# A change to a kernel

A Trainium2 kernel in Tile. Each change is traced through the code before it is run; then its result is given, and at the end why.

## The inputs

From the reference program:

~~~python
D_MODEL = 1024
BATCH = 1
SEQ = 256
DEPTH = 1
DEC_BATCH = 1
DEC_SEQ = 2048
PAST_LEN = 128
CONV_WIDTH = D_MODEL // 2
CONV_GROUPS = 8
CONV_TAPS = 3
N_HEADS = 8
QK_NOPE_DIM = 64
QK_ROPE_DIM = 32
V_HEAD_DIM = 64
ATTN_WIDTH = N_HEADS * V_HEAD_DIM
Q_LORA_RANK = 384
KV_LORA_RANK = 256
MIX_WIDTH = CONV_WIDTH + ATTN_WIDTH
ROPE_THETA = 10000.0
Q_BLOCK = 128
NORM_EPS = 1e-6
SPLIT_SIZES = (CONV_WIDTH, CONV_WIDTH, CONV_WIDTH, CONV_WIDTH,
               Q_LORA_RANK, KV_LORA_RANK, QK_ROPE_DIM, ATTN_WIDTH)
IN_WIDTH = 4 * CONV_WIDTH + Q_LORA_RANK + KV_LORA_RANK + QK_ROPE_DIM + ATTN_WIDTH
kernel_name = "hymba_shortconv_mla_sandwich_encoder"
_drawn_inputs = setup_inputs
def setup_inputs(seed: int = 0) -> dict:
    key = jax.random.key(seed)
    ks = jax.random.split(key, 12)
    f32 = jnp.float32
    nrm = lambda k, shp, scale: (jax.random.normal(k, shp, f32) * scale)
    return {
        "x_prompt": nrm(ks[0], (BATCH, SEQ, D_MODEL), 1.0),
        "x_sample": nrm(ks[1], (DEC_BATCH, DEC_SEQ, D_MODEL), 1.0),
        "norm_pre": 1.0 + nrm(ks[2], (DEPTH, D_MODEL), 0.02),
        "w_in": nrm(ks[3], (DEPTH, D_MODEL, IN_WIDTH), D_MODEL ** -0.5),
        "conv_w": nrm(ks[4], (DEPTH, CONV_TAPS, CONV_WIDTH), CONV_TAPS ** -0.5),
        "q_norm": 1.0 + nrm(ks[5], (DEPTH, Q_LORA_RANK), 0.02),
        "w_uq": nrm(ks[6], (DEPTH, Q_LORA_RANK, N_HEADS * (QK_NOPE_DIM + QK_ROPE_DIM)), Q_LORA_RANK ** -0.5),
        "kv_norm": 1.0 + nrm(ks[7], (DEPTH, KV_LORA_RANK), 0.02),
        "w_ukv": nrm(ks[8], (DEPTH, KV_LORA_RANK, N_HEADS * (QK_NOPE_DIM + V_HEAD_DIM)), KV_LORA_RANK ** -0.5),
        "w_out": nrm(ks[9], (DEPTH, MIX_WIDTH, D_MODEL), MIX_WIDTH ** -0.5),
        "norm_post": 1.0 + nrm(ks[10], (DEPTH, D_MODEL), 0.02),
    }
def setup_inputs(seed=0):
    import zlib
    import numpy as np
    out = dict(_drawn_inputs(seed))
    spreads = {}
    factors = {'q_norm': 8.0, 'kv_norm': 8.0, 'norm_post': 4.123}
    for name, (base, spread) in spreads.items():
        noise = np.random.default_rng([zlib.crc32(name.encode()), seed]).standard_normal(out[name].shape)
        drawn = base * np.exp(spread * noise) if base else spread * noise
        out[name] = __import__('jax').numpy.asarray(drawn.astype(out[name].dtype))
    for name, factor in factors.items():
        out[name] = (out[name] * factor).astype(out[name].dtype)
    return out
~~~

## The kernel

This version passes the check below.

~~~python
from contextlib import ExitStack
import numpy as np
import concourse.bass as bass
import concourse.tile as tile
from concourse import mybir
from concourse.masks import make_identity
from concourse._compat import with_exitstack
F32 = mybir.dt.float32
F32R = mybir.dt.float32r
BF16 = mybir.dt.bfloat16
AF = mybir.ActivationFunctionType
ALU = mybir.AluOpType
AX = mybir.AxisListType
PSUM = bass.MemoryType.PSUM
DRAM = bass.MemoryType.DRAM
P = 128
D = 1024
TS = 2048
TP = 256
T = TS + TP
H = 8
NOPE = 64
ROPE = 32
DQK = NOPE + ROPE
DV = 64
QL = 384
KL = 256
LW = QL + KL + ROPE
CW = 512
EPS = 1e-6
CH = 384
NCH = T // CH
HALF = 3 * CH
SWAP = [(i + 16) % 32 for i in range(32)]
SCALE = float(1.0 / np.sqrt(DQK))
class Ctx:
    pass
def f(ap):
    return ap.bitcast(F32)
def split(nc, hi, lo, src):
    nc.scalar.activation(hi, src, AF.Copy)
    nc.vector.tensor_tensor(lo, src, f(hi), op=ALU.subtract)
def mm3(nc, out, terms):
    n = len(terms)
    for i, (sh, sl, mh, ml) in enumerate(terms):
        nc.tensor.matmul(out, sh, mh, start=(i == 0), stop=False)
        nc.tensor.matmul(out, sh, ml, start=False, stop=False)
        nc.tensor.matmul(out, sl, mh, start=False, stop=(i == n - 1))
def rstd(g, pool, ssq, n, name):
    nc = g.nc
    r = pool.tile([P, 1], F32, tag="rstd", bufs=8, name=name)
    nc.gpsimd.tensor_scalar(r, ssq, 1.0 / n, EPS, op0=ALU.mult, op1=ALU.add)
    nc.gpsimd.tensor_tensor(r, r, g.mhalf, op=ALU.pow)
    return r
def phase1(g, x, w_e, w_lat, npre, qn, kvn, convw):
    nc, tc = g.nc, g.tc
    with ExitStack() as ctx:
        pw = ctx.enter_context(tc.tile_pool(name="p1w", bufs=1))
        pb = ctx.enter_context(tc.tile_pool(name="p1b", bufs=2))
        ps = ctx.enter_context(tc.tile_pool(name="p1ps", bufs=2, space=PSUM))
        g_pre = pw.tile([P, D], F32, name="g_pre")
        g_q = pw.tile([P, QL], F32, name="g_q")
        g_kv = pw.tile([P, KL], F32, name="g_kv")
        cw = pw.tile([P, 4, 3], F32, name="cw")
        wl_hi = pw.tile([P, 8, LW], F32R, name="wl_hi")
        wl_lo = pw.tile([P, 8, LW], F32R, name="wl_lo")
        cu = pw.tile([P, HALF + 4], F32, name="cu")
        gt = pw.tile([P, HALF + 1], F32, name="gt")
        carry = pw.tile([P, 4, 3], F32, name="carry")
        hdn = {}
        xns = {}
        stage = {}
        def load_x(i):
            xt = pb.tile([P, D], F32, tag="xt", bufs=2, name=f"xt{i}")
            nc.sync.dma_start(xt, x[i * P : (i + 1) * P, :])
            ssq = pb.tile([P, 1], F32, tag="ssq", bufs=8, name=f"ssq{i}")
            junk = pb.tile([P, D], BF16, tag="junk", bufs=1, name=f"junk{i}")
            nc.scalar.activation(junk, xt, AF.Square, accum_out=ssq)
            r = rstd(g, pb, ssq, D, f"rx{i}")
            nc.vector.scalar_tensor_tensor(xt, xt, r, g_pre, op0=ALU.mult, op1=ALU.mult)
            xns[i] = xt
        def turn_x(i):
            c, t = divmod(i, 3)
            if t == 0:
                hdn[c] = (
                    pb.tile([P, 8, CH], F32R, tag="hdn_hi", bufs=3, name=f"hdn_hi{c}"),
                    pb.tile([P, 8, CH], F32R, tag="hdn_lo", bufs=3, name=f"hdn_lo{c}"),
                )
            hi, lo = hdn[c]
            xt = xns.pop(i)
            for b in range(2):
                tp = ps.tile([P, 4, P], F32, tag="tp", name=f"tp{i}_{b}")
                for k in range(4):
                    kt = 4 * b + k
                    nc.tensor.transpose(tp[:, k, :], xt[:, kt * P : (kt + 1) * P], g.ident)
                dst = (slice(None), slice(4 * b, 4 * b + 4), slice(t * P, (t + 1) * P))
                split(nc, hi[dst], lo[dst], tp)
        def latents(i):
            c, t = divmod(i, 3)
            hi, lo = hdn[c]
            sl = slice(t * P, (t + 1) * P)
            pq = ps.tile([P, QL], F32, tag="mm", bufs=4, name=f"pq{i}")
            pk = ps.tile([P, KL + ROPE], F32, tag="mm", bufs=4, name=f"pk{i}")
            for o, w in ((pq, slice(0, QL)), (pk, slice(QL, LW))):
                mm3(nc, o, [(hi[:, k, sl], lo[:, k, sl], wl_hi[:, k, w], wl_lo[:, k, w]) for k in range(8)])
            sq = pb.tile([P, 2], F32, tag="ssq2", bufs=4, name=f"sq{i}")
            junk = pb.tile([P, D], BF16, tag="junk", bufs=1, name=f"junkl{i}")
            nc.scalar.activation(junk[:, :QL], pq, AF.Square, accum_out=sq[:, 0:1])
            nc.scalar.activation(junk[:, :KL], pk[:, :KL], AF.Square, accum_out=sq[:, 1:2])
            rq = rstd(g, pb, sq[:, 0:1], QL, f"rq{i}")
            rk = rstd(g, pb, sq[:, 1:2], KL, f"rk{i}")
            ln = pb.tile([P, LW], F32, tag="ln", bufs=2, name=f"ln{i}")
            nc.vector.scalar_tensor_tensor(ln[:, :QL], pq, rq, g_q, op0=ALU.mult, op1=ALU.mult)
            nc.vector.scalar_tensor_tensor(ln[:, QL : QL + KL], pk[:, :KL], rk, g_kv, op0=ALU.mult, op1=ALU.mult)
            nc.scalar.activation(ln[:, QL + KL :], pk[:, KL:], AF.Copy)
            return ln
        def turn_latents(i, ln):
            c, t = divmod(i, 3)
            if t == 0:
                stage[c] = (
                    pb.tile([P, 5, CH], F32, tag="lt", bufs=1, name=f"lt{c}"),
                    pb.tile([ROPE, CH], F32, tag="kpt", bufs=1, name=f"kpt{c}"),
                )
            lt, kp = stage[c]
            sl = slice(t * P, (t + 1) * P)
            ta = ps.tile([P, 3, P], F32, tag="tl", name=f"ta{i}")
            tb = ps.tile([P, 3, P], F32, tag="tl", name=f"tb{i}")
            for k in range(5):
                o = ta[:, k, :] if k < 3 else tb[:, k - 3, :]
                nc.tensor.transpose(o, ln[:, k * P : (k + 1) * P], g.ident)
            nc.tensor.transpose(tb[:ROPE, 2, :], ln[:, QL + KL :], g.ident)
            nc.scalar.activation(lt[:, 0:3, sl], ta, AF.Copy)
            nc.vector.tensor_copy(lt[:, 3:5, sl], tb[:, 0:2, :])
            nc.scalar.activation(kp[:, sl], tb[:ROPE, 2, :], AF.Copy)
            if t == 2:
                tok = slice(c * CH, (c + 1) * CH)
                nc.sync.dma_start(g.lat[:, :, tok], lt)
                nc.sync.dma_start(g.kpe[:, tok], kp)
        wq = []
        def load_w(e, ident):
            w = pb.tile([P, 8, P], F32, tag="w32", bufs=2, name=f"w{ident}")
            nc.sync.dma_start(w, w_e[e])
            hi = pb.tile([P, 8, P], F32R, tag="w_hi", bufs=2, name=f"whi{ident}")
            lo = pb.tile([P, 8, P], F32R, tag="w_lo", bufs=2, name=f"wlo{ident}")
            nc.scalar.activation(hi, w, AF.Copy)
            nc.gpsimd.tensor_tensor(lo, w, f(hi), op=ALU.subtract)
            wq.append((hi, lo))
        seq = [(hf, j, e) for hf in range(2) for j in range(5) for e in range(4)]
        def etile(n):
            hf, j, e = seq[n]
            whi, wlo = wq.pop(0)
            base = 0 if hf == 0 else 1
            for ci in range(3):
                c = 3 * hf + ci
                hi, lo = hdn[c]
                o = ps.tile([P, CH], F32, tag="mm", bufs=4, name=f"o{n}_{ci}")
                mm3(nc, o, [(whi[:, k, :], wlo[:, k, :], hi[:, k, :], lo[:, k, :]) for k in range(8)])
                col = 1 + base + ci * CH
                gcol = base + ci * CH
                if j == 4:
                    za = pb.tile([P, CH], F32, tag="t1", bufs=2, name=f"za{n}_{ci}")
                    nc.scalar.activation(za, o, AF.Silu)
                    nc.sync.dma_start(g.gate[e * P : (e + 1) * P, c * CH : (c + 1) * CH], za)
                    continue
                parts = [(0, CH, col)]
                if c == 5:
                    cut = TS - 5 * CH
                    parts = [(0, cut, col), (cut, CH, col + 1)]
                for a, b, at in parts:
                    cs = cu[:, at + a : at + b]
                    if e == 0:
                        nc.scalar.activation(cs, o[:, a:b], AF.Copy)
                    elif e == 1:
                        nc.vector.tensor_tensor(cs, o[:, a:b], cs, op=ALU.mult)
                gs = gt[:, gcol : gcol + CH]
                if e == 2:
                    nc.scalar.activation(gs, o, AF.Copy)
                elif e == 3:
                    z = pb.tile([P, CH], F32, tag="t1", bufs=2, name=f"z{n}_{ci}")
                    nc.scalar.activation(z, o, AF.Silu)
                    nc.gpsimd.tensor_tensor(gs, gs, z, op=ALU.mult)
                    conv(hf, j, ci)
        def edge(hf, j, before):
            if before:
                if hf == 0:
                    nc.gpsimd.memset(cu[:, 0:1], 0.0)
                else:
                    nc.gpsimd.tensor_copy(cu[:, 0:2], carry[:, j, 0:2])
                    nc.gpsimd.tensor_copy(gt[:, 0:1], carry[:, j, 2:3])
                    nc.gpsimd.memset(cu[:, 2 + TS - HALF : 3 + TS - HALF], 0.0)
                    nc.gpsimd.memset(cu[:, HALF + 3 : HALF + 4], 0.0)
            elif hf == 0:
                nc.gpsimd.tensor_copy(carry[:, j, 0:2], cu[:, HALF - 1 : HALF + 1])
                nc.gpsimd.tensor_copy(carry[:, j, 2:3], gt[:, HALF - 1 : HALF])
        def conv(hf, j, ci):
            c = 3 * hf + ci
            lo_t = c * CH - 1 if c else 0
            hi_t = (c + 1) * CH - 1 if c < 5 else T
            spans = [(lo_t, hi_t)]
            if c == 5:
                spans = [(lo_t, TS), (TS, T)]
            y = pb.tile([P, CH + 1], F32, tag="cy", bufs=2, name=f"cy{hf}_{j}_{ci}")
            for a, b in spans:
                base = a - hf * HALF + (1 if hf == 0 else 2) + (1 if a >= TS else 0)
                n = b - a
                ys = y[:, a - lo_t : b - lo_t]
                nc.scalar.activation(ys, cu[:, base - 1 : base - 1 + n], AF.Copy, scale=cw[:, j, 0:1])
                nc.vector.scalar_tensor_tensor(ys, cu[:, base : base + n], cw[:, j, 1:2], ys, op0=ALU.mult, op1=ALU.add)
                nc.vector.scalar_tensor_tensor(ys, cu[:, base + 1 : base + 1 + n], cw[:, j, 2:3], ys, op0=ALU.mult, op1=ALU.add)
                gb = a - hf * HALF + (0 if hf == 0 else 1)
                nc.gpsimd.tensor_tensor(ys, ys, gt[:, gb : gb + n], op=ALU.mult)
            nc.sync.dma_start(g.mix[j * P : (j + 1) * P, lo_t:hi_t], y[:, : hi_t - lo_t])
        load_x_done = 0
        nc.sync.dma_start(g_pre, npre)
        load_x(0)
        for k in range(8):
            wt = pb.tile([P, LW], F32, tag="wl32", bufs=2, name=f"wl{k}")
            nc.sync.dma_start(wt, w_lat[:, k, :])
            nc.vector.tensor_copy(wl_hi[:, k, :], wt)
            nc.gpsimd.tensor_tensor(wl_lo[:, k, :], wt, f(wl_hi[:, k, :]), op=ALU.subtract)
        nc.sync.dma_start(g_q, qn)
        nc.sync.dma_start(g_kv, kvn)
        nc.sync.dma_start(cw, convw)
        n = 0
        for hf in range(2):
            tiles = list(range(9 * hf, 9 * hf + 9))
            if hf == 0:
                turn_x(0)
            pend = None
            for i in tiles:
                if i + 1 < 9 * hf + 9:
                    load_x(i + 1)
                    turn_x(i + 1)
                ln = latents(i)
                if pend is not None:
                    turn_latents(*pend)
                pend = (i, ln)
            load_w(seq[20 * hf][1] * 4 + seq[20 * hf][2], f"{n}")
            for j in range(5):
                if j < 4:
                    edge(hf, j, True)
                for e in range(4):
                    if n + 1 < 20 * (hf + 1):
                        _, j2, e2 = seq[n + 1]
                        load_w(4 * j2 + e2, f"{n + 1}")
                    if pend is not None:
                        etile(n)
                        turn_latents(*pend)
                        pend = None
                    else:
                        etile(n)
                    n += 1
                if j < 4:
                    edge(hf, j, False)
            if hf == 0:
                load_x(9)
                turn_x(9)
def phase2(g, w_uq, w_uk, w_uv, cosT, sinT):
    nc, tc = g.nc, g.tc
    with ExitStack() as ctx:
        pw = ctx.enter_context(tc.tile_pool(name="p2w", bufs=1))
        pb = ctx.enter_context(tc.tile_pool(name="p2b", bufs=2))
        ps = ctx.enter_context(tc.tile_pool(name="p2ps", bufs=6, space=PSUM))
        ws = {}
        for name, src, kt, n in (("uq", w_uq, 3, 768), ("uk", w_uk, 2, 512), ("uv", w_uv, 2, 512)):
            hi = pw.tile([P, kt, n], F32R, name=f"{name}_hi")
            lo = pw.tile([P, kt, n], F32R, name=f"{name}_lo")
            for k in range(kt):
                wt = pb.tile([P, 768], F32, tag="w32", bufs=2, name=f"{name}{k}")
                nc.sync.dma_start(wt[:, :n], src[:, k, :])
                split(nc, hi[:, k, :], lo[:, k, :], wt[:, :n])
            ws[name] = (hi, lo)
        cs = pw.tile([P, TS], F32, name="cs")
        sn = pw.tile([P, TS], F32, name="sn")
        nc.sync.dma_start(cs, cosT)
        nc.sync.dma_start(sn, sinT)
        chunks = [(i * 512, 512) for i in range(4)] + [(TS, TP)]
        def rope(dst, src, sh_src, pos, n, rows, name):
            t = pb.tile([P, 512], F32, tag="rs", bufs=2, name=f"rs_{name}")
            nc.vector.stream_shuffle(t[:rows, :n], sh_src, SWAP)
            nc.gpsimd.tensor_tensor(t[:rows, :n], t[:rows, :n], sn[:rows, pos : pos + n], op=ALU.mult)
            nc.vector.tensor_tensor(dst, src, cs[:rows, pos : pos + n], op=ALU.mult)
            nc.gpsimd.tensor_tensor(dst, dst, t[:rows, :n], op=ALU.add)
        kp = pw.tile([ROPE, T], F32, name="kp")
        kr = pw.tile([ROPE, T], F32, name="kr")
        kh = pw.tile([ROPE, T], F32R, name="kh")
        kl = pw.tile([ROPE, T], F32R, name="kl")
        nc.sync.dma_start(kp, g.kpe)
        for at, n in chunks:
            sl = slice(at, at + n)
            rope(kr[:, sl], kp[:, sl], kp[:, sl], at % TS, n, ROPE, f"k{at}")
        split(nc, kh, kl, kr)
        nc.sync.dma_start(g.kp[0], f(kh))
        nc.sync.dma_start(g.kp[1], f(kl))
        for ci, (at, n) in enumerate(chunks):
            tok = slice(at, at + n)
            lt = pb.tile([P, 5, 512], F32, tag="lt", name=f"lt{ci}")
            lh = pb.tile([P, 5, 512], F32R, tag="lh", name=f"lh{ci}")
            ll = pb.tile([P, 5, 512], F32R, tag="ll", name=f"ll{ci}")
            nc.sync.dma_start(lt[:, :, :n], g.lat[:, :, tok])
            nc.scalar.activation(lh[:, :, :n], lt[:, :, :n], AF.Copy)
            nc.gpsimd.tensor_tensor(ll[:, :, :n], lt[:, :, :n], f(lh[:, :, :n]), op=ALU.subtract)
            def put(o, dst, rows, heads, d0, name):
                sh = pb.tile([P, 512], F32R, tag="sh", bufs=3, name=f"sh_{name}")
                sl = pb.tile([P, 512], F32R, tag="sl", bufs=3, name=f"sl_{name}")
                split(nc, sh[:, :n], sl[:, :n], o)
                for w, s in ((0, sh), (1, sl)):
                    nc.sync.dma_start(dst[w, heads, d0 : d0 + rows, tok], f(s[:, :n]))
            for m in range(6):
                o = ps.tile([P, 512], F32, tag="o", name=f"q{ci}_{m}")
                hi, lo = ws["uq"]
                msl = slice(m * P, (m + 1) * P)
                mm3(nc, o[:, :n], [(hi[:, k, msl], lo[:, k, msl], lh[:, k, :n], ll[:, k, :n]) for k in range(3)])
                if m < 4:
                    put(o[:, :n], g.q, NOPE, slice(2 * m, 2 * m + 2), 0, f"q{ci}_{m}")
                else:
                    r = pb.tile([P, 512], F32, tag="rp", bufs=2, name=f"rp{ci}_{m}")
                    rope(r[:, :n], o[:, :n], o[:, :n], at % TS, n, P, f"q{ci}_{m}")
                    put(r[:, :n], g.q, ROPE, slice(4 * (m - 4), 4 * (m - 4) + 4), NOPE, f"q{ci}_{m}")
            for m in range(4):
                o = ps.tile([P, 512], F32, tag="o", name=f"k{ci}_{m}")
                hi, lo = ws["uk"]
                msl = slice(m * P, (m + 1) * P)
                mm3(nc, o[:, :n], [(hi[:, k, msl], lo[:, k, msl], lh[:, 3 + k, :n], ll[:, 3 + k, :n]) for k in range(2)])
                put(o[:, :n], g.k, NOPE, slice(2 * m, 2 * m + 2), 0, f"k{ci}_{m}")
            for m in range(n // P):
                o = ps.tile([P, 512], F32, tag="o", name=f"v{ci}_{m}")
                hi, lo = ws["uv"]
                msl = slice(m * P, (m + 1) * P)
                mm3(nc, o, [(lh[:, 3 + k, msl], ll[:, 3 + k, msl], hi[:, k, :], lo[:, k, :]) for k in range(2)])
                sv = pb.tile([P, H, 2 * DV], F32R, tag="sv", bufs=2, name=f"sv{ci}_{m}")
                ov = o.rearrange("p (h d) -> p h d", h=H)
                split(nc, sv[:, :, :DV], sv[:, :, DV:], ov)
                nc.sync.dma_start(g.v[at + m * P : at + (m + 1) * P], f(sv))
def phase3(g):
    nc, tc = g.nc, g.tc
    with ExitStack() as ctx:
        ph = ctx.enter_context(tc.tile_pool(name="p3h", bufs=2))
        pb = ctx.enter_context(tc.tile_pool(name="p3b", bufs=2))
        pss = ctx.enter_context(tc.tile_pool(name="p3s", bufs=4, space=PSUM))
        pst = ctx.enter_context(tc.tile_pool(name="p3t", bufs=3, space=PSUM))
        pso = ctx.enter_context(tc.tile_pool(name="p3o", bufs=1, space=PSUM))
        NT = T // P
        def load_head(h):
            t = Ctx()
            t.h = h
            t.q = [ph.tile([DQK, T], F32R, tag=f"q{w}", name=f"q{w}_{h}") for w in range(2)]
            t.k = [ph.tile([DQK, T], F32R, tag=f"k{w}", name=f"k{w}_{h}") for w in range(2)]
            t.v = ph.tile([P, NT, 2 * DV], F32R, tag="v", name=f"v_{h}")
            t.gate = ph.tile([DV, T], F32, tag="gate", bufs=1, name=f"gate_{h}")
            for w in range(2):
                nc.sync.dma_start(f(t.k[w][:NOPE]), g.k[w, h])
                nc.sync.dma_start(f(t.k[w][NOPE:]), g.kp[w])
                nc.sync.dma_start(f(t.q[w]), g.q[w, h])
            nc.sync.dma_start(f(t.v), g.v[:, h, :].rearrange("(n p) d -> p n d", p=P))
            nc.sync.dma_start(t.gate, g.gate[h * DV : (h + 1) * DV, :])
            return t
        units = []
        for h in range(H):
            for u in range(TS // P):
                units.append((h, u * P, 0, TS))
            for u in range(TP // P):
                units.append((h, TS + u * P, TS, TP))
        heads = {}
        probs = {}
        turned = {}
        cur = {}
        def score_quarter(n, b):
            h, q0, k0, nk = units[n]
            t = heads[h]
            qs = slice(q0, q0 + P)
            if b == 0:
                mx = pb.tile([P, 4], F32, tag="mx", bufs=4, name=f"mx{n}")
                cur[n] = (mx, [])
            mx, tiles = cur[n]
            w = min(512, nk)
            tiles.append(pss.tile([P, 512], F32, tag="s", name=f"s{n}_{b}"))
            s = tiles[-1][:, :w]
            ks = slice(k0 + b * w, k0 + (b + 1) * w)
            mm3(nc, s, [(t.q[0][:, qs], t.q[1][:, qs], t.k[0][:, ks], t.k[1][:, ks])])
            nc.vector.reduce_max(mx[:, b : b + 1], s, axis=AX.X)
            if b == quarters(n) - 1:
                sm = pb.tile([P, 12], F32, tag="sm", bufs=4, name=f"sm{n}")
                nc.vector.tensor_scalar(sm[:, 0 : b + 1], mx[:, 0 : b + 1], -SCALE, None, op0=ALU.mult, op1=ALU.min, accum_out=sm[:, 4:5])
                probs[n] = pb.tile([P, TS], F32, tag="p", bufs=3, name=f"p{n}")
                cur[n] = (sm, tiles)
        def exponent(n, b):
            h, q0, k0, nk = units[n]
            sm, tiles = cur[n]
            nq = quarters(n)
            w = min(512, nk)
            p = probs[n]
            nc.scalar.activation(p[:, b * w : (b + 1) * w], tiles[b][:, :w], AF.Exp, bias=sm[:, 4:5], scale=SCALE, accum_out=sm[:, 5 + b : 6 + b])
            if b < nq - 1:
                return
            del cur[n]
            def normal():
                if nq > 1:
                    nc.vector.tensor_reduce(sm[:, 9:10], sm[:, 5 : 5 + nq], axis=AX.X, op=ALU.add)
                nc.vector.reciprocal(sm[:, 10:11], sm[:, 9:10] if nq > 1 else sm[:, 5:6])
                for a in range(0, nk, 1024):
                    ws = slice(a, min(a + 1024, nk))
                    nc.gpsimd.tensor_scalar(p[:, ws], p[:, ws], sm[:, 10:11], 1.0, op0=ALU.mult, op1=ALU.mult)
            later.append((2, normal))
        def turn_quarter(n, b):
            h, q0, k0, nk = units[n]
            u = n % 2
            kts = min(4, nk // P)
            if u == 0:
                turned[n, b] = [
                    pb.tile([P, 4, 2 * P], F32R, tag=f"pt{w}", bufs=7, name=f"pt{w}_{n}_{b}") for w in range(2)
                ]
            hi, lo = turned[n - u, b]
            tp = pst.tile([P, 4, P], F32, tag="t", name=f"t{n}_{b}")
            p = probs[n]
            for k in range(kts):
                nc.tensor.transpose(tp[:, k, :], p[:, (4 * b + k) * P : (4 * b + k + 1) * P], g.ident)
            dst = (slice(None), slice(0, kts), slice(u * P, (u + 1) * P))
            nc.scalar.activation(hi[dst], tp[:, :kts, :], AF.Copy)
            return lambda: nc.vector.tensor_tensor(lo[dst], tp[:, :kts, :], f(hi[dst]), op=ALU.subtract)
        acc = {}
        later = []
        def values(n, b):
            h, q0, k0, nk = units[n]
            t = heads[h]
            nq = max(1, nk // 512)
            kts = min(4, nk // P)
            if b == 0:
                acc[n] = pso.tile([P, 2 * P], F32, tag="o", name=f"o{n}")
            o = acc[n]
            for k in range(kts):
                vt = t.v[:, k0 // P + 4 * b + k, :]
                for w in range(2):
                    nc.tensor.matmul(o, vt, turned[n, b][w][:, k, :], start=(b == 0 and k == 0 and w == 0), stop=(b == nq - 1 and k == kts - 1 and w == 1))
            del turned[n, b]
            if b == nq - 1:
                return finish(n)
        def finish(n):
            h, q0, k0, nk = units[n]
            t = heads[h]
            o = acc.pop(n)
            top = pb.tile([DV, 2 * P], F32, tag="top", bufs=2, name=f"top{n}")
            nc.scalar.activation(top, o[DV:, :], AF.Copy)
            def rest():
                res = pb.tile([DV, 2 * P], F32, tag="res", bufs=2, name=f"res{n}")
                nc.vector.tensor_tensor(res, o[:DV, :], top, op=ALU.add)
                nc.gpsimd.tensor_tensor(res, res, t.gate[:, q0 : q0 + 2 * P], op=ALU.mult)
                nc.sync.dma_start(g.mix[CW + h * DV : CW + (h + 1) * DV, q0 : q0 + 2 * P], res)
            later.append((1, rest))
        def quarters(n):
            return max(1, units[n][3] // 512)
        heads[0] = load_head(0)
        NU = len(units)
        ctx.enter_context(tc.manual_schedule(engines={mybir.EngineType.PE, mybir.EngineType.DVE, mybir.EngineType.Activation}))
        for n in range(NU + 6):
            if n < NU and n % 18 == 4 and units[n][0] + 1 < H:
                heads[units[n][0] + 1] = load_head(units[n][0] + 1)
            t = n - 2
            v0 = t - 1 if t % 2 else t - 2
            todo, later[:] = list(later), []
            nq = quarters(n) if n < NU else 0
            ns = quarters(t) if 0 <= t < NU else 0
            def due(at):
                for a, fn in todo:
                    if a == at:
                        fn()
            vq = []
            if 0 <= v0 < NU:
                m = quarters(v0)
                vq = list(range(m // 2) if t % 2 else range(m // 2, m))
            lows = []
            if nq:
                score_quarter(n, 0)
            due(1)
            if ns:
                lows.append(turn_quarter(t, 0))
            if nq > 1:
                score_quarter(n, 1)
            due(2)
            for b in range(2, nq):
                score_quarter(n, b)
            for b in range(1, 4):
                if b < ns:
                    lows.append(turn_quarter(t, b))
                while lows:
                    lows.pop(0)()
                if b >= 2 and vq:
                    values(v0, vq.pop(0))
                if b - 1 < nq:
                    exponent(n, b - 1)
            for b in range(3, nq):
                exponent(n, b)
def phase4(g, x, w_out, npost, y):
    nc, tc = g.nc, g.tc
    with ExitStack() as ctx:
        pw = ctx.enter_context(tc.tile_pool(name="p4w", bufs=1))
        pb = ctx.enter_context(tc.tile_pool(name="p4b", bufs=2))
        ps = ctx.enter_context(tc.tile_pool(name="p4ps", bufs=4, space=PSUM))
        hi = pw.tile([P, 8, D], F32R, name="wo_hi")
        lo = pw.tile([P, 8, D], F32R, name="wo_lo")
        for k in range(8):
            wt = pb.tile([P, D], F32, tag="w32", bufs=3, name=f"wo{k}")
            nc.sync.dma_start(wt, w_out[:, k, :])
            split(nc, hi[:, k, :], lo[:, k, :], wt)
        g_post = pw.tile([P, D], F32, name="g_post")
        nc.sync.dma_start(g_post, npost)
        mix = g.mix.rearrange("(k p) t -> p k t", p=P)
        for i in range(T // P):
            sl = slice(i * P, (i + 1) * P)
            m = pb.tile([P, 8, P], F32, tag="m", bufs=3, name=f"m{i}")
            mh = pb.tile([P, 8, P], F32R, tag="mh", name=f"mh{i}")
            ml = pb.tile([P, 8, P], F32R, tag="ml", name=f"ml{i}")
            xt = pb.tile([P, D], F32, tag="xt", bufs=3, name=f"xr{i}")
            nc.sync.dma_start(m, mix[:, :, sl])
            nc.sync.dma_start(xt, x[sl, :])
            nc.scalar.activation(mh, m, AF.Copy)
            nc.gpsimd.tensor_tensor(ml, m, f(mh), op=ALU.subtract)
            o = ps.tile([P, D], F32, tag="o", name=f"o{i}")
            for b in range(2):
                w = slice(b * 512, (b + 1) * 512)
                mm3(nc, o[:, w], [(mh[:, k, :], ml[:, k, :], hi[:, k, w], lo[:, k, w]) for k in range(8)])
            ssq = pb.tile([P, 1], F32, tag="ssq", bufs=4, name=f"ssqo{i}")
            junk = pb.tile([P, D], BF16, tag="junk", bufs=1, name=f"junko{i}")
            nc.scalar.activation(junk, o, AF.Square, accum_out=ssq)
            r = rstd(g, pb, ssq, D, f"ro{i}")
            yt = pb.tile([P, D], F32, tag="yt", name=f"yt{i}")
            nc.vector.scalar_tensor_tensor(yt, o, r, g_post, op0=ALU.mult, op1=ALU.mult)
            nc.vector.tensor_tensor(yt, yt, xt, op=ALU.add)
            nc.sync.dma_start(y[sl, :], yt)
@with_exitstack
def tile_encoder(ctx, tc, x, w_e, w_lat, w_uq, w_uk, w_uv, w_out, convw, npre, qn, kvn, npost, cosT, sinT, y, debug=None):
    nc = tc.nc
    g = Ctx()
    g.nc, g.tc = nc, tc
    dram = ctx.enter_context(tc.tile_pool(name="scratch", bufs=1, space=DRAM))
    cpool = ctx.enter_context(tc.tile_pool(name="const", bufs=1))
    g.lat = dram.tile([P, 5, T], F32, name="lat_s")
    g.kpe = dram.tile([ROPE, T], F32, name="kpe_s")
    g.gate = dram.tile([CW, T], F32, name="gate_s")
    g.mix = dram.tile([D, T], F32, name="mix_s")
    g.q = dram.tile([2, H, DQK, T], F32, name="q_s")
    g.k = dram.tile([2, H, NOPE, T], F32, name="k_s")
    g.kp = dram.tile([2, ROPE, T], F32, name="kp_s")
    g.v = dram.tile([T, H, 2 * DV], F32, name="v_s")
    g.ident = cpool.tile([P, P], F32, name="ident")
    make_identity(nc, g.ident)
    g.mhalf = cpool.tile([P, 1], F32, name="mhalf")
    nc.gpsimd.memset(g.mhalf, -0.5)
    stop = debug[0] if debug else 4
    phase1(g, x, w_e, w_lat, npre, qn, kvn, convw)
    if stop >= 2:
        phase2(g, w_uq, w_uk, w_uv, cosT, sinT)
    if stop >= 3:
        phase3(g)
    if stop >= 4:
        phase4(g, x, w_out, npost, y)
    if debug:
        for name, ap in debug[1].items():
            n = min(ap.shape[0], getattr(g, name).shape[0])
            nc.sync.dma_start(ap[:n], getattr(g, name)[:n])
def _layout(i):
    c = np.ascontiguousarray
    w = {}
    w["x"] = np.concatenate([i["x_sample"][0], i["x_prompt"][0]], axis=0)
    w_in = i["w_in"][0].reshape(8, P, -1).transpose(1, 0, 2)
    starts = [s * CW + j * P for j in range(4) for s in (0, 2, 1, 3)]
    starts += [2720 + j * P for j in range(4)]
    w["w_e"] = c(np.stack([w_in[:, :, s : s + P] for s in starts]))
    w["w_lat"] = c(w_in[:, :, 2048:2720])
    uq = i["w_uq"][0].reshape(3, P, H, DQK)
    uq = np.concatenate([uq[..., :NOPE].reshape(3, P, -1), uq[..., NOPE:].reshape(3, P, -1)], axis=2)
    w["w_uq"] = c(uq.transpose(1, 0, 2))
    ukv = i["w_ukv"][0].reshape(2, P, H, NOPE + DV)
    w["w_uk"] = c(ukv[..., :NOPE].reshape(2, P, -1).transpose(1, 0, 2))
    w["w_uv"] = c(ukv[..., NOPE:].reshape(2, P, -1).transpose(1, 0, 2))
    w["w_out"] = c(i["w_out"][0].reshape(8, P, D).transpose(1, 0, 2))
    w["convw"] = c(i["conv_w"][0].reshape(3, 4, P).transpose(2, 1, 0))
    for n, s in (("npre", "norm_pre"), ("qn", "q_norm"), ("kvn", "kv_norm"), ("npost", "norm_post")):
        w[n] = c(np.broadcast_to(i[s][0], (P, i[s].shape[1])))
    f32 = np.float32
    freqs = f32(1.0) / (f32(10000.0) ** (np.arange(0, ROPE, 2, dtype=f32) / f32(ROPE)))
    ang = np.arange(TS, dtype=f32)[None, :] * freqs[:, None]
    cos, sin = np.cos(ang), np.sin(ang)
    w["cosT"] = c(np.tile(cos, (8, 1)))
    w["sinT"] = c(np.tile(np.concatenate([-sin, sin], axis=0), (4, 1)))
    return w
def kernel(**inputs):
    import concourse.bacc as _bacc
    from concourse.bass_utils import run_bass_kernel_spmd as _run
    nc = _bacc.Bacc("TRN2", target_bir_lowering=False, num_devices=1)
    arrays, args = {}, []
    for name, a in _layout({k: np.asarray(v) for k, v in inputs.items()}).items():
        arrays[f"in_{name}_dram"] = a
        args.append(nc.dram_tensor(f"in_{name}_dram", a.shape, mybir.dt.from_np(a.dtype), kind="ExternalInput").ap())
    args.append(nc.dram_tensor("out_0_dram", (T, D), F32, kind="ExternalOutput").ap())
    with tile.TileContext(nc) as tc:
        tile_encoder(tc, *args)
    r = _run(nc, [arrays], core_ids=[0])
    y = r.results[0]["out_0_dram"]
    return y[TS:][None].copy(), y[:TS][None].copy()
~~~

## The check

Each version is built for the chip and then run in the instruction-level simulator with its race detector on. The run must end, and the outputs must be finite and agree with the reference within bounds. A version can fail by a data race, a semaphore race, a deadlock, NaN or inf, wrong values, a read of memory that it has not written, or a refusal by the build. The simulator fills memory that was never written with NaN and refuses most reads of bytes that still belong to an earlier tile. Tile gives a tile its slot at its first write; tiles of one tag take their slots in the order in which the code first writes them, while other ready work may be reordered; a deadlock over slots is found when the kernel is built.

## Change 1, to the kernel above

~~~diff
--- before.py
+++ after.py
@@ -340,156 +340,187 @@
         pss = ctx.enter_context(tc.tile_pool(name="p3s", bufs=4, space=PSUM))
         pst = ctx.enter_context(tc.tile_pool(name="p3t", bufs=3, space=PSUM))
         pso = ctx.enter_context(tc.tile_pool(name="p3o", bufs=1, space=PSUM))
-        NT = T // P
+        NT = TS // P
+        NQ = TP // P
         def load_head(h):
             t = Ctx()
-            t.h = h
-            t.q = [ph.tile([DQK, T], F32R, tag=f"q{w}", name=f"q{w}_{h}") for w in range(2)]
-            t.k = [ph.tile([DQK, T], F32R, tag=f"k{w}", name=f"k{w}_{h}") for w in range(2)]
+            t.q = [ph.tile([DQK, TS], F32R, tag=f"q{w}", name=f"q{w}_{h}") for w in range(2)]
+            t.k = [ph.tile([DQK, TS], F32R, tag=f"k{w}", name=f"k{w}_{h}") for w in range(2)]
             t.v = ph.tile([P, NT, 2 * DV], F32R, tag="v", name=f"v_{h}")
-            t.gate = ph.tile([DV, T], F32, tag="gate", bufs=1, name=f"gate_{h}")
+            t.gate = ph.tile([DV, TS], F32, tag="gate", bufs=1, name=f"gate_{h}")
+            if h < H:
+                for w in range(2):
+                    nc.sync.dma_start(f(t.k[w][:NOPE]), g.k[w, h, :, :TS])
+                    nc.sync.dma_start(f(t.k[w][NOPE:]), g.kp[w, :, :TS])
+                    nc.sync.dma_start(f(t.q[w]), g.q[w, h, :, :TS])
+                nc.sync.dma_start(f(t.v), g.v[:TS, h, :].rearrange("(n p) d -> p n d", p=P))
+                nc.sync.dma_start(t.gate, g.gate[h * DV : (h + 1) * DV, :TS])
+                return t
             for w in range(2):
-                nc.sync.dma_start(f(t.k[w][:NOPE]), g.k[w, h])
-                nc.sync.dma_start(f(t.k[w][NOPE:]), g.kp[w])
-                nc.sync.dma_start(f(t.q[w]), g.q[w, h])
-            nc.sync.dma_start(f(t.v), g.v[:, h, :].rearrange("(n p) d -> p n d", p=P))
-            nc.sync.dma_start(t.gate, g.gate[h * DV : (h + 1) * DV, :])
+                ks = f(t.k[w]).rearrange("d (h t) -> d h t", h=H)
+                nc.sync.dma_start(ks[:NOPE], g.k[w, :, :, TS:].rearrange("h d t -> d h t"))
+                for i in range(H):
+                    nc.sync.dma_start(ks[NOPE:, i], g.kp[w, :, TS:])
+                nc.sync.dma_start(f(t.q[w]).rearrange("d (h t) -> d h t", h=H), g.q[w, :, :, TS:].rearrange("h d t -> d h t"))
+            for i in range(NQ):
+                src = g.v[TS + i * P : TS + (i + 1) * P]
+                nc.sync.dma_start(f(t.v).rearrange("p (h n) d -> p h n d", h=H)[:, :, i], src)
+            nc.sync.dma_start(t.gate.rearrange("d (h t) -> d h t", h=H), g.gate[:, TS:].rearrange("(h d) t -> d h t", h=H))
             return t
-        units = []
-        for h in range(H):
-            for u in range(TS // P):
-                units.append((h, u * P, 0, TS))
-            for u in range(TP // P):
-                units.append((h, TS + u * P, TS, TP))
+        units = [(h, u) for h in range(H) for u in range(TS // P)] + [(H, 0), (H, 1)]
+        NU = len(units)
         heads = {}
         probs = {}
         turned = {}
         cur = {}
         def score_quarter(n, b):
-            h, q0, k0, nk = units[n]
+            h, u = units[n]
             t = heads[h]
-            qs = slice(q0, q0 + P)
             if b == 0:
-                mx = pb.tile([P, 4], F32, tag="mx", bufs=4, name=f"mx{n}")
+                mx = pb.tile([P, 8], F32, tag="mx", bufs=4, name=f"mx{n}")
                 cur[n] = (mx, [])
             mx, tiles = cur[n]
-            w = min(512, nk)
-            tiles.append(pss.tile([P, 512], F32, tag="s", name=f"s{n}_{b}"))
-            s = tiles[-1][:, :w]
-            ks = slice(k0 + b * w, k0 + (b + 1) * w)
-            mm3(nc, s, [(t.q[0][:, qs], t.q[1][:, qs], t.k[0][:, ks], t.k[1][:, ks])])
-            nc.vector.reduce_max(mx[:, b : b + 1], s, axis=AX.X)
-            if b == quarters(n) - 1:
-                sm = pb.tile([P, 12], F32, tag="sm", bufs=4, name=f"sm{n}")
-                nc.vector.tensor_scalar(sm[:, 0 : b + 1], mx[:, 0 : b + 1], -SCALE, None, op0=ALU.mult, op1=ALU.min, accum_out=sm[:, 4:5])
+            s = pss.tile([P, 512], F32, tag="s", name=f"s{n}_{b}")
+            tiles.append(s)
+            if h < H:
+                qs, ks = slice(u * P, (u + 1) * P), slice(b * 512, (b + 1) * 512)
+                mm3(nc, s, [(t.q[0][:, qs], t.q[1][:, qs], t.k[0][:, ks], t.k[1][:, ks])])
+                nc.vector.reduce_max(mx[:, b : b + 1], s, axis=AX.X)
+            else:
+                at = (4 * u + b) * TP
+                for i in range(NQ):
+                    qs, ks = slice(at + i * P, at + (i + 1) * P), slice(at, at + TP)
+                    mm3(nc, s[:, i * TP : (i + 1) * TP], [(t.q[0][:, qs], t.q[1][:, qs], t.k[0][:, ks], t.k[1][:, ks])])
+                nc.vector.reduce_max(mx[:, 2 * b : 2 * b + 2], s.rearrange("p (a k) -> p a k", a=NQ), axis=AX.X)
+            if b == 3:
+                sm = pb.tile([P, 24], F32, tag="sm", bufs=4, name=f"sm{n}")
+                if h < H:
+                    nc.vector.tensor_scalar(sm[:, 20:24], mx[:, 0:4], -SCALE, None, op0=ALU.mult, op1=ALU.min, accum_out=sm[:, 0:1])
+                else:
+                    nc.vector.tensor_scalar(sm[:, 0:8], mx, -SCALE, None, op0=ALU.mult)
                 probs[n] = pb.tile([P, TS], F32, tag="p", bufs=3, name=f"p{n}")
                 cur[n] = (sm, tiles)
         def exponent(n, b):
-            h, q0, k0, nk = units[n]
+            h, u = units[n]
             sm, tiles = cur[n]
-            nq = quarters(n)
-            w = min(512, nk)
             p = probs[n]
-            nc.scalar.activation(p[:, b * w : (b + 1) * w], tiles[b][:, :w], AF.Exp, bias=sm[:, 4:5], scale=SCALE, accum_out=sm[:, 5 + b : 6 + b])
-            if b < nq - 1:
+            if h < H:
+                nc.scalar.activation(p[:, b * 512 : (b + 1) * 512], tiles[b], AF.Exp, bias=sm[:, 0:1], scale=SCALE, accum_out=sm[:, 8 + b : 9 + b])
+            else:
+                for i in range(NQ):
+                    c = NQ * b + i
+                    nc.scalar.activation(p[:, c * TP : (c + 1) * TP], tiles[b][:, i * TP : (i + 1) * TP], AF.Exp, bias=sm[:, c : c + 1], scale=SCALE, accum_out=sm[:, 8 + c : 9 + c])
+            if b < 3:
                 return
             del cur[n]
             def normal():
-                if nq > 1:
-                    nc.vector.tensor_reduce(sm[:, 9:10], sm[:, 5 : 5 + nq], axis=AX.X, op=ALU.add)
-                nc.vector.reciprocal(sm[:, 10:11], sm[:, 9:10] if nq > 1 else sm[:, 5:6])
-                for a in range(0, nk, 1024):
-                    ws = slice(a, min(a + 1024, nk))
-                    nc.gpsimd.tensor_scalar(p[:, ws], p[:, ws], sm[:, 10:11], 1.0, op0=ALU.mult, op1=ALU.mult)
+                if h < H:
+                    nc.vector.tensor_reduce(sm[:, 12:13], sm[:, 8:12], axis=AX.X, op=ALU.add)
+                    nc.vector.reciprocal(sm[:, 16:17], sm[:, 12:13])
+                    for a in range(0, TS, 1024):
+                        ws = slice(a, a + 1024)
+                        nc.gpsimd.tensor_scalar(p[:, ws], p[:, ws], sm[:, 16:17], 1.0, op0=ALU.mult, op1=ALU.mult)
+                else:
+                    nc.vector.reciprocal(sm[:, 16:24], sm[:, 8:16])
+                    for c in range(8):
+                        ws = slice(c * TP, (c + 1) * TP)
+                        nc.gpsimd.tensor_scalar(p[:, ws], p[:, ws], sm[:, 16 + c : 17 + c], 1.0, op0=ALU.mult, op1=ALU.mult)
             later.append((2, normal))
         def turn_quarter(n, b):
-            h, q0, k0, nk = units[n]
-            u = n % 2
-            kts = min(4, nk // P)
-            if u == 0:
+            h, u = units[n]
+            if h == H or u % 2 == 0:
                 turned[n, b] = [
                     pb.tile([P, 4, 2 * P], F32R, tag=f"pt{w}", bufs=7, name=f"pt{w}_{n}_{b}") for w in range(2)
                 ]
-            hi, lo = turned[n - u, b]
+            hi, lo = turned[n if h == H else n - u % 2, b]
             tp = pst.tile([P, 4, P], F32, tag="t", name=f"t{n}_{b}")
             p = probs[n]
-            for k in range(kts):
+            for k in range(4):
                 nc.tensor.transpose(tp[:, k, :], p[:, (4 * b + k) * P : (4 * b + k + 1) * P], g.ident)
-            dst = (slice(None), slice(0, kts), slice(u * P, (u + 1) * P))
-            nc.scalar.activation(hi[dst], tp[:, :kts, :], AF.Copy)
-            return lambda: nc.vector.tensor_tensor(lo[dst], tp[:, :kts, :], f(hi[dst]), op=ALU.subtract)
+            if h < H:
+                sl = slice(u % 2 * P, (u % 2 + 1) * P)
+                hs, ls, src = hi[:, :, sl], lo[:, :, sl], tp
+            else:
+                hs, ls = (x[:, :NQ, :].rearrange("p k (q t) -> p q k t", q=NQ) for x in (hi, lo))
+                src = tp.rearrange("p (q k) t -> p q k t", q=NQ)
+            nc.scalar.activation(hs, src, AF.Copy)
+            return lambda: nc.vector.tensor_tensor(ls, src, f(hs), op=ALU.subtract)
         acc = {}
         later = []
         def values(n, b):
-            h, q0, k0, nk = units[n]
+            h, u = units[n]
             t = heads[h]
-            nq = max(1, nk // 512)
-            kts = min(4, nk // P)
-            if b == 0:
-                acc[n] = pso.tile([P, 2 * P], F32, tag="o", name=f"o{n}")
-            o = acc[n]
+            if h == H:
+                o = pso.tile([P, 2 * P], F32, tag="o", name=f"o{n}_{b}")
+            else:
+                if b == 0:
+                    acc[n] = pso.tile([P, 2 * P], F32, tag="o", name=f"o{n}")
+                o = acc[n]
+            pt = turned.pop((n, b))
+            first, last = (True, True) if h == H else (b == 0, b == 3)
+            kts = NQ if h == H else 4
             for k in range(kts):
-                vt = t.v[:, k0 // P + 4 * b + k, :]
+                vt = t.v[:, ((4 * u + b) * NQ if h == H else 4 * b) + k, :]
                 for w in range(2):
-                    nc.tensor.matmul(o, vt, turned[n, b][w][:, k, :], start=(b == 0 and k == 0 and w == 0), stop=(b == nq - 1 and k == kts - 1 and w == 1))
-            del turned[n, b]
-            if b == nq - 1:
-                return finish(n)
-        def finish(n):
-            h, q0, k0, nk = units[n]
-            t = heads[h]
-            o = acc.pop(n)
-            top = pb.tile([DV, 2 * P], F32, tag="top", bufs=2, name=f"top{n}")
+                    nc.tensor.matmul(o, vt, pt[w][:, k, :], start=first and k + w == 0, stop=last and k == kts - 1 and w == 1)
+            if not last:
+                return
+            row, q0, gq = (CW + h * DV, u * P, u * P) if h < H else (CW + (4 * u + b) * DV, TS, (4 * u + b) * TP)
+            top = pb.tile([DV, 2 * P], F32, tag="top", bufs=2, name=f"top{n}_{b}")
             nc.scalar.activation(top, o[DV:, :], AF.Copy)
             def rest():
-                res = pb.tile([DV, 2 * P], F32, tag="res", bufs=2, name=f"res{n}")
+                res = pb.tile([DV, 2 * P], F32, tag="res", bufs=2, name=f"res{n}_{b}")
                 nc.vector.tensor_tensor(res, o[:DV, :], top, op=ALU.add)
-                nc.gpsimd.tensor_tensor(res, res, t.gate[:, q0 : q0 + 2 * P], op=ALU.mult)
-                nc.sync.dma_start(g.mix[CW + h * DV : CW + (h + 1) * DV, q0 : q0 + 2 * P], res)
-            later.append((1, rest))
-        def quarters(n):
-            return max(1, units[n][3] // 512)
+                nc.gpsimd.tensor_tensor(res, res, t.gate[:, gq : gq + 2 * P], op=ALU.mult)
+                nc.sync.dma_start(g.mix[row : row + DV, q0 : q0 + 2 * P], res)
+            if h == H:
+                rest()
+            else:
+                later.append((1, rest))
         heads[0] = load_head(0)
-        NU = len(units)
         ctx.enter_context(tc.manual_schedule(engines={mybir.EngineType.PE, mybir.EngineType.DVE, mybir.EngineType.Activation}))
-        for n in range(NU + 6):
-            if n < NU and n % 18 == 4 and units[n][0] + 1 < H:
+        for n in range(NU + 4):
+            if n < NU and n % 16 == 4 and units[n][0] + 1 <= H:
                 heads[units[n][0] + 1] = load_head(units[n][0] + 1)
             t = n - 2
-            v0 = t - 1 if t % 2 else t - 2
+            sc, tr = n < NU, 0 <= t < NU
+            vq = []
+            if tr and units[t][0] == H:
+                vq = [(t, b) for b in range(4)]
+            if units[min(max(t, 0), NU - 1)][0] < H or t == NU - 2:
+                v0 = t - 1 if t % 2 else t - 2
+                if v0 >= 0:
+                    vq = [(v0, b) for b in ((0, 1) if t % 2 else (2, 3))] + vq
             todo, later[:] = list(later), []
-            nq = quarters(n) if n < NU else 0
-            ns = quarters(t) if 0 <= t < NU else 0
             def due(at):
                 for a, fn in todo:
                     if a == at:
                         fn()
-            vq = []
-            if 0 <= v0 < NU:
-                m = quarters(v0)
-                vq = list(range(m // 2) if t % 2 else range(m // 2, m))
             lows = []
-            if nq:
+            if sc:
                 score_quarter(n, 0)
             due(1)
-            if ns:
+            if tr:
                 lows.append(turn_quarter(t, 0))
-            if nq > 1:
+            if sc:
                 score_quarter(n, 1)
             due(2)
-            for b in range(2, nq):
-                score_quarter(n, b)
+            for b in (2, 3):
+                if sc:
+                    score_quarter(n, b)
             for b in range(1, 4):
-                if b < ns:
+                if tr:
                     lows.append(turn_quarter(t, b))
                 while lows:
                     lows.pop(0)()
                 if b >= 2 and vq:
-                    values(v0, vq.pop(0))
-                if b - 1 < nq:
+                    values(*vq.pop(0))
+                if sc:
                     exponent(n, b - 1)
-            for b in range(3, nq):
-                exponent(n, b)
+            if sc:
+                exponent(n, 3)
+            for v in vq:
+                values(*v)
 def phase4(g, x, w_out, npost, y):
     nc, tc = g.nc, g.tc
     with ExitStack() as ctx:
~~~

### Trace

1. Hunks in order, all in `phase3`.
 - `NT = TS // P` (16), `NQ = TP // P` (2). The q, k, v and gate tiles shrink to TS columns. `load_head(8)` packs the prompt part of all eight heads into one tile set.
 - `units` becomes 8·16 sample units plus `(8, 0)` and `(8, 1)`, so NU = 130 and units 128 and 129 are the prompt ones.
 - `score_quarter`: `mx` grows to 8 columns, `sm` to 24. A prompt quarter holds two [128, 256] score blocks in one bank of tag `s`.
 - `exponent` / `normal`: new `sm` columns; eight sums for a prompt unit.
 - `turn_quarter`: prompt units get their own `pt` tiles, written through a permuted view.
 - `values`: `finish` is folded in. Prompt quarters each take a new PSUM tile of tag `o` (pool `p3o`, bufs=1) and call `rest()` at once; sample heads still use `later.append((1, rest))`.
 - Main loop: `range(NU + 4)`, a head load at `n % 16 == 4`, and a new `vq`.

2. Loads. `n % 16 == 4` gives n = 4, 20, ..., 116, loading heads 1 to 8. Head 2 reuses head 0's q/k/v slots. Head 0's last pair is unit 14; at n = 17 (t = 15) quarters 0 and 1 run, and at n = 18 (t = 16) quarters 2 and 3. That precedes n = 20 in code. The gate tag has one slot: gate 1 is traced at n = 4 while gate 0 is read until n = 19. Could this block the stores of `res` behind it? SP is not among the manual engines, so ready stores may go ahead of the gate load. No cycle comes from here.

3. Shapes for head 8. `f(t.k[w]).rearrange("d (h t) -> d h t", h=H)` gives [96, 8, 256]. Rows 0 to 63 come from `g.k[w, :, :, TS:]`, and rows 64 to 95 from eight copies of `g.kp[w, :, TS:]`. q has 96 rows, all filled. v: `(h n)` = 8·2 = 16, and for i = 0, 1 the view [128, 8, 128] matches `g.v[TS + i*P : ...]`. Gate: 512 rows as `(h d)` and 256 columns, filling 64 × 2048. Each byte read later is written, and partitions stay in dim 0 on the SBUF side.

4. Scores. For prompt unit u and quarter b, the packed head is 4u + b and `at` = (4u+b)·256. Two accumulation groups land in columns 0-255 and 256-511 of one bank. Does the second `start` spoil the first? The Trainium skill says it clears the bits and not the data, and the first group is finished by then, so its data stays. `mx[:, 2*b : 2*b+2]` over b = 0..3 fills all 8 columns before `tensor_scalar(sm[:, 0:8], mx, ...)`. A sample unit uses 4 columns of `mx` and reads only those.

5. Softmax columns. Sample: bias in column 0, sums 8 to 11, total 12, reciprocal 16, scratch 20 to 23. Prompt: biases 0 to 7, sums 8 to 15, reciprocals 16 to 23. No column overlaps another live one. p column block c = 2b + i holds head 4u+b and query tile i.

6. Turning. Transpose j of quarter b takes p block 4b + j, that is query tile j // 2 and key chunk j % 2. `src` is `(q k)`, the destination is `hi[:, :2, :]` as `p q k t`, so key chunk k has both query tiles side by side. `values` reads `pt[w][:, k, :]` for k < 2 with v index (4u+b)·2 + k. The arithmetic agrees, and the unwritten half `[:, 2:]` is never read.

7. `pt` slots, bufs=7. Steady state: at even t two old quarters remain, three new are written, then one is consumed: 5 live at most. At t = 128, (126,2) and (126,3) are live plus up to three of 128 before the first `values`; again 5. At t = 129 all earlier ones are consumed. Enough slots.

8. PSUM counts 4 + 3 + 1 = 8 banks. SBUF shrinks (q/k from 2304 to 2048 columns), so no space sum is needed.

9. The single `o` slot in steady state. At even t, `values(v0, 3)` finishes o; its `top` copy is on ACT, and `rest`, which reads `o[:DV, :]` on DVE, is queued for the next trip. Next trip n+1: `due(1)` runs it, and only afterwards does `values(v0, 0)` of the next pair write a new o. With one bank this order is right: DVE read first, PE write later.

10. The tail. n = 129, t = 127: v0 = 126, quarters 0 and 1. n = 130, t = 128 = NU-2: `vq` starts as (128,0..3), then (126,2), (126,3) are put in front. At b = 2 `values(126, 2)`; at b = 3 `values(126, 3)`. The latter has h = 7 < H, so it emits `top` on ACT and does `later.append((1, rest))`. `todo` was already copied at the head of this trip, so that `rest` runs only at n = 131.

11. Still at n = 130, `for v in vq: values(*v)` runs `values(128, 0)`. It creates `o128_0` in tag `o`, whose only slot is held by `o126`. Question: who releases `o126`? Its accessors are the matmuls, the `top` copy, and `tensor_tensor(res, o[:DV, :], top, ...)` of the delayed `rest`, traced at n = 131. So the first matmul of (128,0) must wait for that DVE addition.

12. Where does that addition stand on DVE? `values(128, 0)` calls its own `rest()` immediately, placing `res128_0` on DVE at n = 130. It reads `o128_0`, so it waits for the matmuls of (128,0). `manual_schedule` names PE, DVE and Activation, which keeps these engines in code order. DVE thus has `res128_0` before `res126_3`. Chain: res126_3 is behind res128_0 on DVE; res128_0 needs PE's matmuls on o128_0; those need o126's slot; the slot needs res126_3. The cycle is closed.

13. Could another path free it? The `res` tag has two slots, no help; `top` on ACT does not release o, because DVE also reads it. Nothing flushes `later` between (126,3) and (128,0). Even apart from the fixed order, `res` tiles are first written in code order, which also puts res128_0 first.

14. Remaining: n = 131 turns 129, and its values run with immediate `rest()`s in matching order; n = 132 and 133 are empty. These would be fine.

15. Weighing: layout, softmax and slot counts trace clean. The deferred `rest` of unit 126 against the immediate `rest` of (128,0) over the one-bank `o` pool is a certain cycle on every schedule. The forecast is a deadlock over slots, found when the kernel is built.

Verdict before the run: it deadlocks (chance of passing: 4 in 100).

### Result

The version deadlocked.

~~~text
DeadlockException: Deadlock detected!
Tile gate_8_16387 (needed by I-16410, InstDMACopy from kernel.py::368) is waiting for a slot of tag 'gate' of pool 'p3h' (bufs=1); all of that tag's slots are held by gate_7_15037.
Tile o128_0_17680 (needed by I-17681, InstMatmult from kernel.py::465) is waiting for a slot of tag 'o' of pool 'p3o' (bufs=1); all of that tag's slots are held by o126_17587.
If the tiles on a line above must be live at the same time, raise bufs= for their tag or give some of them another tag.
  line 627, in kernel: with tile.TileContext(nc) as tc:
~~~

## Trying a fix

Step 12 found it: `o126` holds the only `o` slot that `o128_0` wants, because unit 126's `rest` is deferred past 128's. `gate_7`, read by that `rest`, holds `gate_8` back too. Unit 126 (`NU - 4`) must call `rest` at once; other deferrals can stay.

~~~diff
--- before.py
+++ after.py
@@ -474,5 +474,5 @@
                 nc.gpsimd.tensor_tensor(res, res, t.gate[:, gq : gq + 2 * P], op=ALU.mult)
                 nc.sync.dma_start(g.mix[row : row + DV, q0 : q0 + 2 * P], res)
-            if h == H:
+            if h == H or n == NU - 4:
                 rest()
             else:
~~~

With NU = 130 the condition picks unit 126 alone, so its DVE addition and gate product are traced before `values(128, 0)`. That frees `o126` and then `gate_7`, and `gate_8` can load. At most five of seven `pt` slots are live, and no tile is added. The remaining risk is a fault in the packed prompt views or values that the deadlock hid; their indices agree on a recount. Chance of passing: 90 in 100.

The patched version passed the check.

The run confirms that calling unit 126's `rest` at once clears both waits; the patched version was not run on a chip. The patch cures the fault. It gives up only the deferral of unit 126's `rest` and keeps the packed prompt units. Calling and removing the entries of `later` just before the closing `for v in vq` would be another place to mend, which was not run. The packed views, passed here, had no run that tested them alone.

## Why change 1 failed

The deciding rule comes from the code's fixed engine order and the stated slot rule: with `bufs=1`, the new tile waits for every reader of the old one, so on an engine held in code order no such reader may stand behind work that waits on the new tile. Before the change every unit's `rest` was deferred alike, and `due(1)` of the next trip ran it before the next pair's first write to the accumulator slot.

On a chip. The build stops while the instructions are being ordered, so no program exists and nothing reaches a chip.

The trace in hindsight. The forecast was right: steps 11 and 12 decided it, placing "`res128_0` on DVE at n = 130" ahead of the addition that frees `o126`.

One sentence is too broad: step 2's "No cycle comes from here" does not hold for the last gate load. Step 2 looked at the one-slot gate tag early in the run and did not follow `gate_8`. `res128_0` is multiplied by `gate_8`, which waits for `gate_7`, whose last reader is the `rest` of unit 126. That `rest` takes a `res` slot only after the four `res128` tiles, and with two slots `res128_2` already needs `res128_0` or `res128_1` released, both of which are multiplied by `gate_8`, so the gate slot closes a second cycle. The one patched line breaks both cycles.

The failure left the layout and softmax doubts of steps 3 to 6 open; the patched version keeps those lines and passes the check.

To carry over. When a change makes some tiles' last reads immediate while others stay deferred, and they share a tag with too few slots for both tiles, trace the trip where the two kinds meet. On each engine held in code order, check that the old tile's reads stand before anything that depends on the new tile, and look for the same cycle through the other tags that the delayed work uses.
